# A change to a kernel

A Trainium2 kernel in Tile. Each change is traced through the code before it is run; then its result is given, and at the end why.

## The inputs

From the reference program:

~~~python
D_MODEL = 1024
BATCH = 1
SEQ = 512
DEPTH = 2
HEAD_DIM = 64
N_A_LAYERS = DEPTH // 2
N_B_LAYERS = DEPTH - N_A_LAYERS
MEM_LEN = 256
MEM_HEADS = 4
MEM_W = MEM_HEADS * HEAD_DIM
RWKV_HEADS = (D_MODEL - MEM_W) // HEAD_DIM
RWKV_W = RWKV_HEADS * HEAD_DIM
DECAY_LORA = 64
AAA_LORA = 64
GATE_LORA = 128
RWKV_SHIFT_W = 3 * RWKV_W + DECAY_LORA + AAA_LORA + GATE_LORA
A_IN_W = RWKV_SHIFT_W + MEM_W
DIL_GROUPS = ((128, 1), (512, 4), (2048, 16))
DIL_GROUP_HEADS = 4
DIL_HEADS = len(DIL_GROUPS) * DIL_GROUP_HEADS
DIL_W = DIL_HEADS * HEAD_DIM
DIL_OUT_W = DIL_GROUP_HEADS * HEAD_DIM
BLOCK = 128
NUM_BUCKETS = 32
MAX_DISTANCE = 2048
D_FF = 2816
NORM_EPS = 1e-6
LNX_EPS = 64e-5
NEG_INF = -1e30
kernel_name = 'yoco_rwkv7_dilated_macaron_hybrid'
~~~

The reference program's inputs, by name, type and shape:

~~~text
x: float32 [1, 512, 1024]
mem: float32 [1, 256, 1024]
ffn_pre_norm: float32 [2, 1024]
ffn_pre_w_in: float32 [2, 1024, 5632]
ffn_pre_w_out: float32 [2, 2816, 1024]
mix_norm: float32 [2, 1024]
ffn_post_norm: float32 [2, 1024]
ffn_post_w_in: float32 [2, 1024, 5632]
ffn_post_w_out: float32 [2, 2816, 1024]
mem_norm: float32 [2, 1024]
mem_w_kv: float32 [2, 1024, 512]
mem_q_norm: float32 [2, 64]
mem_k_norm: float32 [2, 64]
a_w_in: float32 [1, 1024, 2816]
a_shift_mu: float32 [1, 2560]
a_w0: float32 [1, 768]
a_w_up: float32 [1, 64, 768]
a_a0: float32 [1, 768]
a_a_up: float32 [1, 64, 768]
a_g_up: float32 [1, 128, 768]
a_kk_scale: float32 [1, 768]
a_k_a: float32 [1, 768]
a_r_k: float32 [1, 12, 64]
a_lnx_g: float32 [1, 768]
a_lnx_b: float32 [1, 768]
a_w_out: float32 [1, 1024, 1024]
b_w_q: float32 [1, 1024, 1024]
b_q_norm: float32 [1, 64]
b_w_out: float32 [1, 512, 1024]
kv_norm: float32 [1024]
kv_w: float32 [1024, 1536]
kv_k_norm: float32 [64]
rel_bias: float32 [32, 12]
~~~

## The kernel

This version passes the check below. Parts that the changes do not touch are left out, as marked.

~~~python
import math
from contextlib import ExitStack
import numpy as np
import concourse.bass as bass
import concourse.tile as tile
from concourse import mybir
from concourse._compat import with_exitstack
F32 = mybir.dt.float32
F32R = mybir.dt.float32r
AF = mybir.ActivationFunctionType
ALU = mybir.AluOpType
AX = mybir.AxisListType
PSUM = bass.MemoryType.PSUM
P = 128
T = 512
D = 1024
KD = D // P
FF = 2816
NF = FF // P
HD = 64
NPAIR = 6
MEM = 256
C = 64
WB = 4
NCH = T // C
DIL = 4
# ... lines 27 to 39 left out
def constants():
    f = np.float32
    i = np.arange(P)
    same = (i[:, None] // HD == i[None, :] // HD).astype(f)
# ... lines 44 to 49 left out
    first = ((s // 2 == t // 2) & (s % 2 == 0) & (t % 2 == 1)).astype(f)
    ident = np.eye(P, dtype=f)
# ... lines 52 to 69 left out
def tiles_of(w):
    k, f = w.shape
    return np.ascontiguousarray(w.reshape(k // P, P, f // P, P).transpose(2, 1, 0, 3))
def swapped(n):
    return np.arange(n).reshape(-1, 2, HD)[:, ::-1].reshape(-1)
def pack(x, mem, ffn_pre_norm, ffn_pre_w_in, ffn_pre_w_out, mix_norm, ffn_post_norm, ffn_post_w_in,
         ffn_post_w_out, mem_norm, mem_w_kv, mem_q_norm, mem_k_norm, a_w_in, a_shift_mu, a_w0, a_w_up,
         a_a0, a_a_up, a_g_up, a_kk_scale, a_k_a, a_r_k, a_lnx_g, a_lnx_b, a_w_out, b_w_q, b_q_norm,
         b_w_out, kv_norm, kv_w, kv_k_norm, rel_bias):
    a = {}
    a["xT"] = x[0].T.reshape(KD, P, T).transpose(1, 0, 2)
    a["memT"] = mem[0].T.reshape(KD, P, MEM).transpose(1, 0, 2)
    sw = swapped(768)
    order = np.concatenate([np.arange(2304, 2560)] + [
        np.concatenate([768 + j * P + np.arange(P), j * P + np.arange(P), 1536 + sw[j * P:(j + 1) * P]])
        for j in range(NPAIR)] + [np.arange(2560, 2816)])
    for l in range(2):
        a[f"w1_{l}0"] = tiles_of(ffn_pre_w_in[l])
        a[f"w2_{l}0"] = tiles_of(ffn_pre_w_out[l])
        a[f"w1_{l}1"] = tiles_of(ffn_post_w_in[l])
        a[f"w2_{l}1"] = tiles_of(ffn_post_w_out[l])
        a[f"wmem_{l}"] = tiles_of(mem_w_kv[l])
# ... lines 92 to 98 stand in the diff
    a["rel"] = rel_bias
    vec = []
    def col(v):
        vec.append(np.asarray(v).reshape(-1, P))
        return sum(x.shape[0] for x in vec) - vec[-1].shape[0]
    at = {}
    for l in range(2):
        at[f"g{l}0"], at[f"g{l}m"], at[f"g{l}1"] = col(ffn_pre_norm[l]), col(mix_norm[l]), col(ffn_post_norm[l])
        at[f"gmem{l}"] = col(mem_norm[l])
        at[f"mq{l}"], at[f"mk{l}"] = col(np.tile(mem_q_norm[l], 2)), col(np.tile(mem_k_norm[l], 2))
    at["gkv"] = col(kv_norm)
    at["kvk"], at["bq"] = col(np.tile(kv_k_norm, 2)), col(np.tile(b_q_norm[0], 2))
    at["mu"] = col(a_shift_mu[0][order[:2560]])
# ... lines 112 to 118 left out
SLOTS = {"AR": 2, "MA": 2, "MB": 2, "krv": 6}
# ... lines 120 to 129 left out
class Operand:
    def __init__(self, net, gain, square=True, n=T, pool=None, tags=("uh", "ul")):
        self.net, self.gain, self.square, self.n = net, gain, square, n
        self.pool, self.tags = pool or net.xp, tags
        self.parts, self.acc = [], None
    def add(self, x):
        net, nc, n = self.net, self.net.nc, self.n
        j = len(self.parts)
        h = self.pool.tile([P, n], F32R, tag=self.tags[0], bufs=KD, name=net.nm(self.tags[0]))
        l = self.pool.tile([P, n], F32R, tag=self.tags[1], bufs=KD, name=net.nm(self.tags[1]))
        net.split_into(h, l, x, net.v(self.gain, j))
        self.parts.append((h, l))
        if self.square:
            sq = net.xp.tile([P, T], F32, tag="sq", bufs=3, name=net.nm("sq"))[:, :n]
            nc.scalar.activation(sq, x, AF.Square)
# ... lines 145 to 154 stand in the diff
def weave(strands):
    now = 0.0
    live = [[0.0, s] for s in strands]
    while live:
        ready = [x for x in live if x[0] <= now] or [min(live, key=lambda x: x[0])]
        cur = ready[0]
        now = max(now, cur[0])
        try:
            busy, lag = next(cur[1])
        except StopIteration:
            live.remove(cur)
            continue
        now += busy
        cur[0] = now + lag
def until(test):
    n = 0
    while not test():
        n += 1
        assert n < 100000, "a strand waits for ever"
        yield 0.0, 0.3
def run(gen):
    for _ in gen:
        pass
class Net:
    def __init__(self, tc, ctx, ap, at):
        self.tc, self.nc, self.ap, self.at = tc, tc.nc, ap, at
        self.cp = ctx.enter_context(tc.tile_pool(name="const", bufs=1))
        self.wp = ctx.enter_context(tc.tile_pool(name="weights", bufs=2))
        self.xp = ctx.enter_context(tc.tile_pool(name="state", bufs=1))
        self.n = 0
        self.split = 0
    def nm(self, s):
        self.n += 1
        return f"{s}_{self.n}"
# ... lines 189 to 196 left out
    def load_constants(self):
# ... lines 198 to 201 left out
        off = 0
        for n, w in zip(CONST_N, CONST_W):
            setattr(self, n, t[:, off:off + w])
            off += w
    def v(self, name, j=0):
        c = self.at[name] + j
        return self.vec[:, c:c + 1]
# ... lines 209 to 214 stand in the diff
        lo = self.wp.tile([P, WB, P], F32R, tag="wlo", bufs=4, name=self.nm("wlo"))[:, :nb]
        nc.scalar.activation(hi, raw, AF.Copy)
        self.split += 1
        eng = nc.vector if self.split % 2 and not self.busy_vector else nc.gpsimd
# ... lines 219 to 224 stand in the diff
        for c in range(0, nk, WB):
            for ps, src in jobs:
                blocks = sorted(order[c:c + WB])
                assert blocks[-1] - blocks[0] == len(blocks) - 1
                hi, lo = self.weight(src[:, blocks[0]:blocks[-1] + 1])
                for i, k in enumerate(order[c:c + WB]):
                    xh, xl = mov[k]
                    w = k - blocks[0]
                    first, last = c + i == 0, c + i == nk - 1
                    self.nc.tensor.matmul(ps, hi[:, w], xh, start=first, stop=False)
                    self.nc.tensor.matmul(ps, hi[:, w], xl, start=False, stop=False)
                    self.nc.tensor.matmul(ps, lo[:, w], xh, start=False, stop=last)
                    yield (3 * 0.216 if ps.shape[-1] > 256 else 3 * 0.109), 0.0
    def split_into(self, hi, lo, src, gain=None):
        nc = self.nc
        if gain is None:
            nc.scalar.activation(hi, src, AF.Copy)
            nc.vector.tensor_tensor(lo, src, hi.bitcast(F32), op=ALU.subtract)
# ... lines 243 to 263 stand in the diff
            hp = ctx.enter_context(tc.tile_pool(name=self.nm("ffn"), bufs=2, reuse_waits="tile"))
# ... lines 265 to 281 stand in the diff
                hl = hp.tile([P, T], F32R, tag="hl", bufs=NF, name=self.nm("hl"))
                self.split_into(hh, hl, hm)
                h.append((hh, hl))
# ... lines 285 to 306 stand in the diff
            yield from self.dense([(ps, self.ap[f"wmem_{layer}"][j])], u.parts)
            t = tmp()
            nc.vector.tensor_tensor(t, ps, r, op=ALU.mult)
            if j < 2:
                yield from self.head_norm(kh[:, j], t, self.v(f"mk{layer}"), tmp, bank, MEM)
            else:
                yield 0.0, 1.0
                tp = bank("sc")[:, :MEM]
                for b in range(2):
                    nc.tensor.transpose(tp[:, b * P:(b + 1) * P], t[:, b * P:(b + 1) * P], self.ident)
                nc.scalar.activation(vt[:, :, (j - 2) * P:(j - 1) * P], tp.rearrange("p (b u) -> p b u", u=P), AF.Copy)
                yield 0.22, 0.0
    def head_norm(self, out, t, gain, tmp, bank, n):
        nc = self.nc
        sq = tmp()
        nc.scalar.activation(sq, t, AF.Square)
        yield 0.0, 0.9
        ps = bank("sc")[:, :n]
        nc.tensor.matmul(ps, self.same, sq, start=True, stop=True)
        nc.scalar.activation(sq, ps, AF.Sqrt, bias=self.eps, scale=1.0 / HD)
        yield n * 0.00168, 1.0
        yield from self.invert(sq)
        nc.vector.scalar_tensor_tensor(out, t, gain, sq, op0=ALU.mult, op1=ALU.mult)
        yield 0.0, 0.8
    def invert(self, t):
# ... lines 332 to 381 stand in the diff
            pool = ctx.enter_context(tc.tile_pool(name="mixa", bufs=1, reuse_waits="tile"))
            pp = ctx.enter_context(tc.tile_pool(name="psa", bufs=2, space=PSUM, reuse_waits="tile"))
            def bank(tag, shape=(P, T)):
                return pp.tile(list(shape), F32, tag=tag, bufs=BANKS[tag], name=self.nm(tag))
            self.bank, self.pool, self.tmps, self.probs = bank, pool, 8, ("krv", 6)
            self.reset = pool.tile([P, T], F32, name="reset")
# ... lines 388 to 393 left out
            def derived(name, m, b=None):
                t = pool.tile([P, NPAIR], F32, name=self.nm(name))
                src = self.vec[:, self.at[name]:self.at[name] + NPAIR]
# ... lines 397 to 401 left out
            self.cols = dict(hw0=derived("w0", 0.5), ha0=derived("a0", 0.5), nkks=derived("kks", -1.0),
                             hka=derived("ka", 0.5), oka=derived("ka", -0.5, 1.0))
            om = [self.big("y", 8) for _ in range(2)]
            self.lo, self.gl = pool.tile([P, T], F32, name="lo"), pool.tile([P, T], F32, name="gl")
            q, rr = [], []
            self.lora = {}
            self.krv = [None] * NPAIR
            self.made = [None] * NPAIR
            self.solved = {}
            ys = []
            def shifted(ps, m, out):
                p = pool.tile([P, T + 1], F32, tag="pshift", bufs=2, name=self.nm("p"))
                nc.gpsimd.memset(p[:, 0:1], 0.0)
                nc.vector.tensor_tensor(p[:, 1:], ps, rr[0], op=ALU.mult)
                d = self.tmp()
# ... lines 417 to 425 stand in the diff
                nc.scalar.activation(self.gl, self.gl, AF.Tanh, scale=0.5)
                nc.vector.tensor_scalar(self.gl, self.gl, 0.5, 0.5, op0=ALU.mult, op1=ALU.add)
                for j in range(NPAIR):
                    yield from until(lambda: j < 2 or self.made[j - 2])
                    self.lora[j] = pool.tile([P, 2, P], F32, tag="lora", bufs=3, name=self.nm("lora"))
                    nc.sync.dma_start(self.lora[j][:, 0], self.ap["lo_up"][:, j * P:(j + 1) * P])
                    nc.sync.dma_start(self.lora[j][:, 1], self.ap["g_up"][:, j * P:(j + 1) * P])
                    tiles = []
                    for i in range(3):
                        ps = bank("mm")
                        yield from self.dense([(ps, w[2 + 3 * j + i])], u.parts)
                        t = self.big("krv", 6)
                        shifted(ps, 2 + 3 * j + i, t)
                        tiles.append(t)
                    self.krv[j] = tiles
                for i in range(2):
                    ps = bank("mm")
                    yield from self.dense([(ps, w[20 + i])], u.parts)
                    yield from until(lambda: self.made[NPAIR - 2])
# ... lines 445 to 453 stand in the diff
                    yield from self.rwkv_prepare(j)
            def scan(e):
                for j in range(NPAIR):
                    yield from until(lambda: self.made[j])
                    yield from self.rwkv_solve(j, e)
            def finish():
                for j in range(NPAIR):
                    yield from until(lambda: self.made[j])
# ... lines 462 to 477 stand in the diff
    def tmp(self):
        return self.big("tmp", self.tmps)
    def turned(self, src):
        ps = self.bank("sc", (P, 4, P))
        for b in range(4):
            self.nc.tensor.transpose(ps[:, b], src(b), self.ident)
        return ps
    def rwkv_prepare(self, j):
# ... lines 486 to 488 left out
        k, r, v = self.krv[j]
        lora = self.lora[j]
        zw = self.bank("sc")
        pe.matmul(zw, lora[:HD, 0], self.lo[:HD], start=True, stop=True)
        lw = self.tmp()
        act.activation(lw, zw, AF.Tanh, bias=col["hw0"], scale=0.5)
# ... lines 495 to 499 left out
        act.activation(ta, za, AF.Tanh, bias=col["ha0"], scale=0.5)
        yield 0.86, 0.6
        sq = self.tmp()
        act.activation(sq, k, AF.Square, scale=col["nkks"])
# ... lines 504 to 506 left out
        E = self.big("E", 2, (P, NCH, C + 1))
# ... lines 508 to 511 left out
        act.activation(Ei, L, AF.Exp, scale=-1.0)
        ss = self.bank("sc")
        pe.matmul(ss, self.same, sq, start=True, stop=True)
# ... lines 515 to 522 left out
        AR = self.big("AR", 2, (P, 4, 2, P))
# ... lines 524 to 542 left out
        ps = self.turned(lambda b: v[:, b * P:(b + 1) * P])
        vt = self.big("vt", 2, (P, 4, P))
# ... lines 545 to 552 left out
    def rwkv_solve(self, j, e):
# ... lines 554 to 556 left out
        AR, beta, kappa, vt = d["AR"], d["beta"], d["kappa"], d["vt"]
        mine, vals = own(e), own(1 - e)
        MA, MB = self.big("MA", SLOTS["MA"], (P, 4, 2, P)), self.big("MB", SLOTS["MB"], (P, 4, 2, P))
        for b in range(4):
            ps = self.bank("sc")
            pe.matmul(ps[:, :256], beta[mine, b * P:(b + 1) * P], AR[mine, b], start=True, stop=True,
                      skip_group_check=True)
            pe.matmul(ps[:, 256:], kappa[mine, b * P:(b + 1) * P], AR[mine, b], start=True, stop=True,
                      skip_group_check=True)
# ... lines 566 to 571 left out
        ps = self.bank("sc", (P, 4, P))
# ... lines 573 to 578 left out
        gp.tensor_tensor(TT, TT, wide(self.ident), op=ALU.add)
        yield 0.0, 2.8
        for lv in LEVELS:
# ... lines 582 to 588 left out
            X = self.big("tx", 3, (P, 4, P))
# ... lines 590 to 596 left out
        ps = self.bank("sc", (P, 4, P))
# ... lines 598 to 601 left out
        ps = self.bank("sc", (P, 4, P))
# ... lines 603 to 608 left out
    def rwkv_finish(self, j, y):
# ... lines 610 to 612 left out
        E, AR, vt, bv = d["E"], d["AR"], d["vt"], d["bv"]
# ... lines 614 to 620 left out
        py, G = [None] * 2, [None] * 2
        pt = self.big("pt")
        G = self.big("G", 1, (P, NCH, HD))
        H = self.big("H", 1, (P, NCH, HD))
        for e in range(2):
            yield from until(lambda: (j, e) in self.solved)
            wu, MB = self.solved[j, e]
# ... lines 628 to 630 left out
            for b in range(4):
                pe.matmul(ps[:, b * P:(b + 1) * P], wu[:, b], MB[:, b, 0], start=b == 0, stop=False,
                          skip_group_check=True)
# ... lines 634 to 636 left out
            for b in range(4):
                pe.matmul(ps[vals, b * P:(b + 1) * P], vt[:, b, vals], MB[:, b, 1], start=False, stop=False,
                          skip_group_check=True)
            yield 0.87, 0.0
            gps = self.bank("sc", (P, NCH, HD))
            for b in range(4):
                pe.matmul(gps[mine, 2 * b:2 * b + 2], wu[:, b, mine], tb[:, b, :, mine], start=True, stop=True,
                          skip_group_check=True)
# ... lines 645 to 648 left out
            for c in range(NCH - 1):
                pe.matmul(z[:, c], tb[:, c // 2, c % 2, mine], wu[:, c // 2, vals], start=c == 0, stop=False,
                          skip_group_check=True)
                pe.matmul(z[:, c], tk[:, c // 2, c % 2, mine], vt[:, c // 2, vals], start=False, stop=False,
                          skip_group_check=True)
                if c % 3 == 2:
                    yield 0.67, 0.0
        for c in range(1, NCH):
            for e in range(2):
                mine, vals = own(e), own(1 - e)
                z = py[e][mine].rearrange("p (c u) -> p c u", u=HD)
                if c > 1:
                    pe.matmul(z[:, c - 1], G[mine, c - 1], H[mine, c - 1], start=False, stop=False,
                              skip_group_check=True)
# ... lines 663 to 674 left out
        pe.matmul(mean, self.same, y0, start=True, stop=True)
        vec.scalar_tensor_tensor(y0, mean, -1.0 / HD, y0, op0=ALU.mult, op1=ALU.add)
        sq = self.tmp()
        act.activation(sq, y0, AF.Square)
        yield 0.86, 1.8
        var = self.bank("sc")
        pe.matmul(var, self.same, sq, start=True, stop=True)
        act.activation(sq, var, AF.Sqrt, bias=self.epsx, scale=1.0 / HD)
        yield 0.86, 2.2
        yield from self.invert(sq)
        vec.scalar_tensor_tensor(y0, y0, self.v("lg", j), sq, op0=ALU.mult, op1=ALU.mult)
        yield 0.0, 0.7
        vec.scalar_tensor_tensor(y0, y0, self.v("lb", j), bv, op0=ALU.add, op1=ALU.add)
        g = self.bank("sc")
        pe.matmul(g, self.lora[j][:, 1], self.gl, start=True, stop=True)
# ... lines 690 to 702 stand in the diff
        rel = pool.tile([32, 12], F32, tag="rel", bufs=1, name="rel")
        nc.sync.dma_start(rel, self.ap["rel"])
        hot = pool.tile([32, n], F32, tag="hot", bufs=1, name="hot")
        nc.sync.dma_start(hot, self.ap["hot"])
        neg = pool.tile([12, n], F32, tag="neg", bufs=1, name="neg")
        nc.sync.dma_start(neg, self.ap["neg"])
        for c in range(0, n, T):
            w = min(T, n - c)
            ps = bank("sc")[:12, :w]
            nc.tensor.matmul(ps, rel, hot[:, c:c + w], start=True, stop=True)
            nc.vector.tensor_tensor(neg[:, c:c + w], neg[:, c:c + w], ps, op=ALU.add)
            yield 0.86, 0.0
        nc.sync.dma_start(rows, neg)
# ... lines 716 to 722 stand in the diff
            pool = ctx.enter_context(tc.tile_pool(name="mixb", bufs=1, reuse_waits="tile"))
            pp = ctx.enter_context(tc.tile_pool(name="psb", bufs=2, space=PSUM, reuse_waits="tile"))
            def bank(tag, shape=(P, T)):
                return pp.tile(list(shape), F32, tag=tag, bufs=BANKS[tag], name=self.nm(tag))
            self.bank, self.pool, self.tmps, self.probs = bank, pool, 7, ("mpr", 2)
            bias = pool.tile([P, 4, 9, P], F32, name="bias")
            base = bdram[0:1, 0:1, 0:1]
            for j in range(4):
                nc.sync.dma_start(bias[:, j], bass.AP(tensor=base.tensor, offset=base.offset + j * 9 * 256 + 127,
                                                      ap=[[36 * 256 - 1, P], [256, 9], [1, P]]))
            ukv = Operand(self, "gkv", square=False, pool=pool, tags=("kvh", "kvl"))
            for j in range(KD):
                x = self.tmp()
                nc.sync.dma_start(x, kvin[:, j])
                ukv.add(x)
            gain = pool.tile([P, 1], F32, name="qgain")
            nc.vector.tensor_scalar(gain, self.v("bq"), 0.125, None, op0=ALU.mult)
            kh = pool.tile([P, 6, T], F32, name="kh")
# ... lines 741 to 754 stand in the diff
            later = []
            def projections():
                for s in range(2):
                    for m in (s, 2 + s, 4 + s):
                        for kind in "kvq":
                            yield from until(lambda: len(later) < 3)
                            yield from project(kind, m)
                for m in (6, 7):
                    yield from project("q", m)
            def settle():
                n = 0
                while n < 20:
                    yield from until(lambda: later)
                    kind, m, t = later.pop(0)
                    n += 1
                    if kind == "v":
                        yield 0.0, 0.5
                        ps = self.turned(lambda b: t[:, b * P:(b + 1) * P])
                        nc.scalar.activation(vt[:, :, m * P:(m + 1) * P], ps, AF.Copy)
                        yield 0.44, 0.5
                    elif kind == "k":
                        yield from self.head_norm(kh[:, m], t, self.v("kvk"), self.tmp, bank, T)
                    elif m < 6:
# ... lines 778 to 787 stand in the diff
                        ps1 = bank("sc", (P, 2, P))
                        for g in range(2):
                            m = 2 * (g + 1) + j // 2
                            nc.tensor.matmul(ps1[:, g], q[m][rows, qs], kh[rows, m, qs], start=True, stop=True,
                                             skip_group_check=True)
                        s = pool.tile([P, 6, P], F32, tag="prob", bufs=3, name=self.nm("prob"))
                        nc.vector.tensor_tensor(s[:, :4], ps0.rearrange("p (k u) -> p k u", u=P),
                                                bias[:, j, 3 - t:7 - t], op=ALU.add)
                        nc.vector.tensor_tensor(s[:, 4:], ps1, bias[:, j, 7:], op=ALU.add)
                        yield 1.3, 1.4
                        sf = s.rearrange("p k u -> p (k u)")
                        mx = pool.tile([P, 1], F32, tag="dmx", bufs=4, name=self.nm("dmx"))
                        nc.vector.tensor_reduce(mx, sf, axis=AX.X, op=ALU.max)
                        nc.vector.tensor_scalar(mx, mx, -1.0, None, op0=ALU.mult)
                        yield 0.0, 1.2
                        sm = pool.tile([P, 1], F32, tag="dsm", bufs=4, name=self.nm("dsm"))
                        nc.scalar.activation(sf, sf, AF.Exp, bias=mx, accum_out=sm)
                        nc.vector.reciprocal(sm, sm)
                        yield 0.0, 1.4
                        nc.vector.tensor_scalar(sf, sf, sm, None, op0=ALU.mult)
                        yield 0.0, 0.7
                        pt = pool.tile([P, 6, P], F32, tag="probT", bufs=2, name=self.nm("probT"))
                        for k0, k1 in ((0, 4), (4, 6)):
                            ps = bank("sc", (P, 4, P))
                            for k in range(k0, k1):
# ... lines 813 to 843 stand in the diff
        op = Operand(net, "g00")
        for j in range(KD):
# ... lines 846 to 868 stand in the diff
    from concourse.bass_utils import run_bass_kernel_spmd
    arrays, at = pack(**{k: np.asarray(v) for k, v in inputs.items()})
    nc = bacc.Bacc("TRN2", target_bir_lowering=False, num_devices=1, dynamic_dma_scratch_size=1024)
    ap = {n: nc.dram_tensor(n, a.shape, mybir.dt.from_np(a.dtype), kind="ExternalInput").ap()
          for n, a in arrays.items()}
    out = nc.dram_tensor("outT", (P, KD, T), F32, kind="ExternalOutput").ap()
# ... lines 875 to 877 left out
    got = np.asarray(got).reshape(P, KD, DIL, P).transpose(3, 2, 1, 0).reshape(T, D)
    return np.ascontiguousarray(got)[None]
~~~

## The check

Each version is built for the chip and then run in the instruction-level simulator with its race detector on. The run must end, and the outputs must be finite and agree with the reference within bounds. A version can fail by a data race, a semaphore race, a deadlock, NaN or inf, wrong values, a read of memory that it has not written, or a refusal by the build. The simulator fills memory that was never written with NaN and refuses most reads of bytes that still belong to an earlier tile. Tile gives a tile its slot at its first write; tiles of one tag take their slots in the order in which the code first writes them, while other ready work may be reordered; a deadlock over slots is found when the kernel is built. The race detector takes semaphore waits and drains, with what follows from them, as order. Queue order serves between TensorE's matmuls and transposes, except in the row-tile case below; on another engine it does not order a compute instruction's write after an earlier compute instruction's read, whatever the distance. It also counts as data races, when nothing orders them, two engines on one PSUM bank and 32-partition quadrant, reads included; two matmuls from different row tiles of one tiling mode into one bank and quadrant; and two Pool instructions in which different Q7 cores both read or both write the same 16 partitions, the cores being counted from each operand's start partition. A wait on an engine's compute instruction covers its earlier compute instructions. Most reads of SBUF or PSUM bytes last written under another tensor's name are refused, padding included.

## Change 1, to the kernel above

~~~diff
--- before.py
+++ after.py
@@ -92,7 +92,7 @@
     a["wa_in"] = tiles_of(a_w_in[0][:, order])
     a["wa_out"] = tiles_of(a_w_out[0][np.concatenate([sw, np.arange(768, 1024)])])
     a["wb_q"] = tiles_of(b_w_q[0])
-    a["wb_out"] = tiles_of(b_w_out[0])
+    a["wb_out"] = tiles_of(b_w_out[0][np.r_[0:128, 256:512, 128:256]])
     a["w_kv"] = tiles_of(kv_w)
     a["lo_up"] = np.concatenate([a_w_up[0], a_a_up[0]], 0)
     a["g_up"] = a_g_up[0][:, sw]
@@ -145,10 +145,10 @@
             if j:
                 nc.vector.tensor_tensor(sq, sq, self.acc, op=ALU.add)
             self.acc = sq
-    def rstd(self, ps, tag="rstd"):
+    def rstd(self, ps):
         net, nc, n = self.net, self.net.nc, self.n
         nc.tensor.matmul(ps[:, :n], net.ones, self.acc, start=True, stop=True)
-        r = net.xp.tile([P, T], F32, tag=tag, bufs=1, name=net.nm(tag))[:, :n]
+        r = net.xp.tile([P, T], F32, tag="rstd", bufs=3, name=net.nm("rstd"))[:, :n]
         nc.scalar.activation(r, ps[:, :n], AF.Sqrt, bias=net.eps, scale=1.0 / D)
         nc.vector.reciprocal(r, r)
         return r
@@ -209,6 +209,8 @@
     def weight(self, src):
         nc = self.nc
         nb = src.shape[1]
+        if self.ready:
+            return self.ready.pop(0)
         raw = self.wp.tile([P, WB, P], F32, tag="raw", bufs=6, name=self.nm("raw"))[:, :nb]
         nc.sync.dma_start(raw, src)
         hi = self.wp.tile([P, WB, P], F32R, tag="whi", bufs=4, name=self.nm("whi"))[:, :nb]
@@ -219,6 +221,7 @@
         eng.tensor_tensor(lo, raw, hi.bitcast(F32), op=ALU.subtract)
         return hi, lo
     busy_vector = False
+    ready = ()
     def dense(self, jobs, mov, order=None):
         nk = jobs[0][1].shape[1]
         order = order or list(range(nk))
@@ -243,21 +246,22 @@
         else:
             nc.scalar.activation(hi, src, AF.Copy, scale=gain)
             nc.vector.scalar_tensor_tensor(lo, src, gain, hi.bitcast(F32), op0=ALU.mult, op1=ALU.subtract)
-    def add_state(self, xin, j, ps, scale, nexts, dst, permute=False):
+    def add_state(self, xin, j, ps, nexts, dst, scale=None, permute=False):
         nc = self.nc
         old = self.xp.tile([P, T], F32, tag="xin", bufs=2, name=self.nm("xin"))
         nc.sync.dma_start(old, xin[:, j])
         x = self.xp.tile([P, T], F32, tag="x", bufs=2, name=self.nm("x"))
-        if permute:
-            view = lambda t: t.rearrange("p (i r) -> p r i", r=DIL)
-            nc.vector.scalar_tensor_tensor(
-                x.rearrange("p (r i) -> p r i", r=DIL), view(ps), scale, view(old), op0=ALU.mult, op1=ALU.add)
+        if scale is None:
+            nc.vector.tensor_tensor(x, ps, old, op=ALU.add)
         else:
-            nc.vector.scalar_tensor_tensor(x, ps, scale, old, op0=ALU.mult, op1=ALU.add)
+            view = (lambda t: t.rearrange("p (i r) -> p r i", r=DIL)) if permute else (lambda t: t)
+            out = x.rearrange("p (r i) -> p r i", r=DIL) if permute else x
+            nc.vector.scalar_tensor_tensor(out, view(ps), 0.5, view(scale), op0=ALU.mult, op1=ALU.mult)
+            nc.vector.tensor_tensor(out, out, view(old), op=ALU.add)
         for op in nexts:
             op.add(x)
         nc.sync.dma_start(dst[:, j], x)
-    def ffn(self, xin, which, u, nexts, dst, permute=False, rtag="rstd", extra=None):
+    def ffn(self, xin, which, u, nexts, dst, permute=False, before=None, after=None):
         nc, tc = self.nc, self.tc
         w1, w2 = self.ap[f"w1_{which}"], self.ap[f"w2_{which}"]
         with ExitStack() as ctx:
@@ -265,17 +269,16 @@
             pp = ctx.enter_context(tc.tile_pool(name=self.nm("ffnps"), bufs=8, space=PSUM, reuse_waits="tile"))
             def bank():
                 return pp.tile([P, T], F32, tag="mm", name=self.nm("fps"))
-            r = None
+            r = u.rstd(bank())
             h = []
             for m in range(NF):
+                if m == 2 and before:
+                    run(before(hp, lambda tag: bank()))
                 g, up = bank(), bank()
                 run(self.dense([(g, w1[m]), (up, w1[NF + m])], u.parts))
-                if m == 0:
-                    r = u.rstd(bank(), rtag)
                 gs = hp.tile([P, T], F32, tag="gs", name=self.nm("gs"))
                 nc.vector.tensor_tensor(gs, g, r, op=ALU.mult)
                 nc.scalar.activation(gs, gs, AF.Silu)
-                nc.gpsimd.tensor_tensor(gs, gs, r, op=ALU.mult)
                 hm = hp.tile([P, T], F32, tag="hm", name=self.nm("hm"))
                 nc.vector.tensor_tensor(hm, up, gs, op=ALU.mult)
                 hh = hp.tile([P, T], F32R, tag="hh", bufs=NF, name=self.nm("hh"))
@@ -285,22 +288,25 @@
             for j in range(KD):
                 ps = bank()
                 run(self.dense([(ps, w2[j])], h))
-                self.add_state(xin, j, ps, 0.5, nexts, dst, permute)
-            if extra:
-                run(extra(hp, lambda tag: bank()))
+                self.add_state(xin, j, ps, nexts, dst, r, permute)
+            if after:
+                run(after(hp, lambda tag: bank()))
         return r
-    def memory_kv(self, layer, pool, bank, out):
+    def memory_operand(self, layer, pool, bank, to):
         nc = self.nc
         u = Operand(self, f"gmem{layer}", n=MEM, pool=pool, tags=("mh", "ml"))
-        def tmp():
-            return pool.tile([P, MEM], F32, tag="mt", bufs=3, name=self.nm("mtmp"))
         for j in range(KD):
-            x = tmp()
+            x = pool.tile([P, MEM], F32, tag="mt", bufs=3, name=self.nm("mem"))
             nc.sync.dma_start(x, self.ap["memT"][:, j])
             u.add(x)
             yield 0.0, 1.0
-        r = u.rstd(bank("mm"), "rmem")
+        to.extend([u, u.rstd(bank("mm"))])
         yield 0.43, 0.0
+    def memory_kv(self, layer, pool, bank, operand, out):
+        nc = self.nc
+        def tmp():
+            return pool.tile([P, MEM], F32, tag="mt", bufs=3, name=self.nm("mtmp"))
+        u, r = operand
         kh, vt = out
         for j in range(4):
             ps = bank("mm")[:, :MEM]
@@ -332,50 +338,51 @@
         for c in range(0, t.shape[-1], P):
             self.nc.vector.reciprocal(t[:, c:c + P], t[:, c:c + P])
             yield 0.0, 0.9
-    def memory_attention(self, q, layer, kv, pool, bank, outs):
+    def memory_attention(self, e, q, qn, layer, kv, pool, bank, outs):
         nc = self.nc
         kh, vt = kv
+        t = self.tmp()
+        yield from self.head_norm(t, q[e], self.v(f"mq{layer}"), self.tmp, bank, T)
+        qn[e] = t
         for j in range(2):
-            qn = self.tmp()
-            yield from self.head_norm(qn, q[j], self.v(f"mq{layer}"), self.tmp, bank, T)
-            for e in range(2):
-                rows = slice(e * HD, (e + 1) * HD)
-                pr = [self.big(*self.probs, (P, 2, MEM)) for _ in range(2)]
-                mx = pool.tile([P, 4], F32, tag="mx", bufs=4, name=self.nm("mx"))
-                sm = pool.tile([P, 4], F32, tag="sm", bufs=4, name=self.nm("sm"))
-                for h in range(2):
-                    lg = bank("sc", (P, 2, MEM))
-                    for i in range(2):
-                        b = 2 * h + i
-                        nc.tensor.matmul(lg[:, i], qn[rows, b * P:(b + 1) * P], kh[rows, j], start=True, stop=True,
-                                         skip_group_check=True)
-                    nc.vector.tensor_reduce(mx[:, 2 * h:2 * h + 2], lg, axis=AX.X, op=ALU.max)
-                    nc.vector.tensor_scalar(mx[:, 2 * h:2 * h + 2], mx[:, 2 * h:2 * h + 2], -0.125, None, op0=ALU.mult)
-                    for i in range(2):
-                        b = 2 * h + i
-                        nc.scalar.activation(pr[h][:, i], lg[:, i], AF.Exp, bias=mx[:, b:b + 1], scale=0.125,
-                                             accum_out=sm[:, b:b + 1])
-                    yield 0.86, 1.5
-                nc.vector.reciprocal(sm, sm)
+            yield from until(lambda: j in qn)
+            rows = slice(e * HD, (e + 1) * HD)
+            pr = [self.big(*self.probs, (P, 2, MEM)) for _ in range(2)]
+            mx = pool.tile([P, 4], F32, tag="mx", bufs=4, name=self.nm("mx"))
+            sm = pool.tile([P, 4], F32, tag="sm", bufs=4, name=self.nm("sm"))
+            for h in range(2):
+                lg = bank("sc", (P, 2, MEM))
+                for i in range(2):
+                    b = 2 * h + i
+                    nc.tensor.matmul(lg[:, i], qn[j][rows, b * P:(b + 1) * P], kh[rows, j], start=True, stop=True,
+                                     skip_group_check=True)
+                nc.vector.tensor_reduce(mx[:, 2 * h:2 * h + 2], lg, axis=AX.X, op=ALU.max)
+                nc.vector.tensor_scalar(mx[:, 2 * h:2 * h + 2], mx[:, 2 * h:2 * h + 2], -0.125, None, op0=ALU.mult)
+                for i in range(2):
+                    b = 2 * h + i
+                    nc.scalar.activation(pr[h][:, i], lg[:, i], AF.Exp, bias=mx[:, b:b + 1], scale=0.125,
+                                         accum_out=sm[:, b:b + 1])
+                yield 0.86, 1.5
+            nc.vector.reciprocal(sm, sm)
+            for b in range(4):
+                nc.vector.tensor_scalar(pr[b // 2][:, b % 2], pr[b // 2][:, b % 2], sm[:, b:b + 1], None, op0=ALU.mult)
+                yield 0.0, 0.4
+            pts = []
+            for k in range(2):
+                pt = bank("sc")
                 for b in range(4):
-                    nc.vector.tensor_scalar(pr[b // 2][:, b % 2], pr[b // 2][:, b % 2], sm[:, b:b + 1], None, op0=ALU.mult)
-                    yield 0.0, 0.4
-                pts = []
-                for k in range(2):
-                    pt = bank("sc")
-                    for b in range(4):
-                        nc.tensor.transpose(pt[:, b * P:(b + 1) * P], pr[b // 2][:, b % 2, k * P:(k + 1) * P], self.ident)
-                    ptb = self.tmp()
-                    nc.scalar.activation(ptb, pt, AF.Copy)
-                    pts.append(ptb)
-                    yield 0.44, 0.5
-                po = bank("sc")
-                for k in range(2):
-                    nc.tensor.matmul(po[rows], vt[:, k, j * P + e * HD:j * P + (e + 1) * HD], pts[k],
-                                     start=k == 0, stop=k == 1, skip_group_check=True)
-                nc.scalar.activation(outs[j][rows], po[rows], AF.Copy)
-                yield 1.72, 0.5
-    def mixer_a(self, xin, u, kv, nexts, dst):
+                    nc.tensor.transpose(pt[:, b * P:(b + 1) * P], pr[b // 2][:, b % 2, k * P:(k + 1) * P], self.ident)
+                ptb = self.tmp()
+                nc.scalar.activation(ptb, pt, AF.Copy)
+                pts.append(ptb)
+                yield 0.44, 0.5
+            po = bank("sc")
+            for k in range(2):
+                nc.tensor.matmul(po[rows], vt[:, k, j * P + e * HD:j * P + (e + 1) * HD], pts[k],
+                                 start=k == 0, stop=k == 1, skip_group_check=True)
+            nc.scalar.activation(outs[j][rows], po[rows], AF.Copy)
+            yield 1.72, 0.5
+    def mixer_a(self, xin, u, kv, mid, nexts, dst):
         nc, tc = self.nc, self.tc
         w = self.ap["wa_in"]
         with ExitStack() as ctx:
@@ -417,9 +424,9 @@
                 nc.gpsimd.tensor_tensor(d, p[:, :T], p[:, 1:], op=ALU.subtract)
                 nc.vector.scalar_tensor_tensor(out, d, self.v("mu", m), p[:, 1:], op0=ALU.mult, op1=ALU.add)
             def projections():
+                rr.append(u.rstd(bank("sc")))
                 ps = [bank("mm"), bank("mm")]
                 yield from self.dense([(ps[0], w[0]), (ps[1], w[1])], u.parts)
-                rr.append(u.rstd(bank("sc")))
                 shifted(ps[0], 0, self.lo)
                 nc.scalar.activation(self.lo[:HD], self.lo[:HD], AF.Tanh)
                 shifted(ps[1], 1, self.gl)
@@ -445,9 +452,10 @@
                     t = self.big("krv", 6)
                     nc.vector.tensor_tensor(t, ps, rr[0], op=ALU.mult)
                     q.append(t)
-            def memory():
+            qn = {}
+            def memory(e):
                 yield from until(lambda: len(q) == 2 and self.made[NPAIR - 1])
-                yield from self.memory_attention(q, 0, kv, pool, bank, om)
+                yield from self.memory_attention(e, q, qn, 0, kv, pool, bank, om)
             def prepare():
                 for j in range(NPAIR):
                     yield from until(lambda: self.krv[j] and (j < 2 or len(ys) > j - 2))
@@ -462,16 +470,21 @@
                     y = self.big("y", 8)
                     yield from self.rwkv_finish(j, y)
                     ys.append(y)
+            def first_pass():
+                yield from until(lambda: len(ys) == NPAIR - 1)
+                parts = [tuple(self.xp.tile([P, T], F32R, tag=t, bufs=KD, name=self.nm(t)) for t in ("uh", "ul"))
+                         for _ in ys]
+                for p, y in zip(parts, ys[:]):
+                    self.split_into(*p, y)
+                    yield 0.0, 0.6
+                yield from self.project_out(xin, parts, 0, "wa_out", bank, [], mid)
             self.busy_vector = True
-            weave([finish(), scan(0), scan(1), prepare(), memory(), projections()])
-            pairs = [self.big(t, SLOTS[t], (P, 2, T), F32R) for t in ("AR", "AR", "MA", "MA", "MB", "MB")]
-            pairs = [(t[:, 0], t[:, 1]) for t in pairs]
-            pairs += [tuple(self.big("krv", 6, dtype=F32R) for _ in range(2)) for _ in range(2)]
-            src = [ys[0], ys[1], ys[2], ys[3], ys[4], om[0], om[1], ys[5]]
-            for (h, l), y in zip(pairs, src):
-                self.split_into(h, l, y)
-            parts = pairs[:5] + [pairs[7]] + pairs[5:7]
-            self.project_out(xin, parts, [0, 1, 2, 3, 4, 6, 7, 5], "wa_out", bank, nexts, dst)
+            weave([finish(), scan(0), scan(1), prepare(), memory(0), memory(1), projections(), first_pass()])
+            pairs = [self.big(t, SLOTS[t], (P, 2, T), F32R) for t in ("AR", "MA", "MB")]
+            parts = [(t[:, 0], t[:, 1]) for t in pairs]
+            for p, y in zip(parts, (ys[5], om[0], om[1])):
+                self.split_into(*p, y)
+            run(self.project_out(mid, parts, 5, "wa_out", bank, nexts, dst))
             self.busy_vector = False
     def big(self, tag, bufs=1, shape=(P, T), dtype=F32):
         return self.pool.tile(list(shape), dtype, tag=tag, bufs=bufs, name=self.nm(tag))
@@ -690,13 +703,13 @@
         yield 0.86, 0.2
         vec.tensor_tensor(y, g, y0, op=ALU.mult)
         yield 0.0, 0.7
-    def project_out(self, xin, parts, order, wname, bank, nexts, dst):
+    def project_out(self, xin, parts, first, wname, bank, nexts, dst):
         w = self.ap[wname]
         for j in range(0, KD, 2):
             ps = [bank("mm") for _ in range(2)]
-            run(self.dense([(ps[i], w[j + i]) for i in range(2)], parts, order))
+            yield from self.dense([(ps[i], w[j + i][:, first:first + len(parts)]) for i in range(2)], parts)
             for i in range(2):
-                self.add_state(xin, j + i, ps[i], 1.0, nexts, dst)
+                self.add_state(xin, j + i, ps[i], nexts, dst)
     def bias_rows(self, rows, dst, pool, bank):
         nc = self.nc
         n = 9 * 256
@@ -716,7 +729,7 @@
         for h, v, n in [x for j in range(4) for x in ((j, 0, 7), (4 + j, 7, 1), (8 + j, 8, 1))]:
             nc.sync.dma_start(dst[:, h % 4, v * 256:(v + n) * 256],
                               rows[h:h + 1, v * 256:(v + n) * 256].broadcast_to([P, n * 256]))
-    def mixer_b(self, xin, u, rkv, kvin, kv, bdram, nexts, dst):
+    def mixer_b(self, xin, u, rkv, kvin, kv, bdram, mid, nexts, dst):
         nc, tc = self.nc, self.tc
         wq, wkv = self.ap["wb_q"], self.ap["w_kv"]
         with ExitStack() as ctx:
@@ -741,14 +754,12 @@
             vt = pool.tile([P, 4, 768], F32, name="vt")
             q = [pool.tile([P, T], F32, name=self.nm("qn")) for _ in range(8)]
             om = [pool.tile([P, T], F32, name=self.nm("yb")) for _ in range(4)]
-            rr = []
+            rr = [u.rstd(bank("sc"))]
             done = set()
             def project(kind, m):
                 ps = bank("mm")
                 src, par = (wq[m], u.parts) if kind == "q" else (wkv[m + 6 * (kind == "v")], ukv.parts)
                 yield from self.dense([(ps, src)], par)
-                if kind == "q" and not rr:
-                    rr.append(u.rstd(bank("sc")))
                 t = q[m] if kind == "q" and m >= 6 else self.tmp()
                 nc.vector.tensor_tensor(t, ps, rr[0] if kind == "q" else rkv, op=ALU.mult)
                 later.append((kind, m, t))
@@ -778,10 +789,11 @@
                         yield from self.head_norm(q[m], t, gain, self.tmp, bank, T)
                     done.add((kind, m))
             def dilated(par):
-                for j in range(4):
+                for unit in range(par, 16, 3):
+                    j, t = unit // 4, unit % 4
                     yield from until(lambda: all((k, 2 * g + j // 2) in done for k in "kvq" for g in range(3)))
                     rows = own(j % 2)
-                    for t in range(par, 4, 2):
+                    if True:
                         qs = slice(t * P, (t + 1) * P)
                         ps0 = bank("sc")
                         nc.tensor.matmul(ps0, q[j // 2][rows, qs], kh[rows, j // 2], start=True, stop=True)
@@ -813,31 +825,39 @@
                                 nc.tensor.transpose(ps[:, k - k0], s[:, k], self.ident)
                             nc.scalar.activation(pt[:, k0:k1], ps[:, :k1 - k0], AF.Copy)
                         yield 0.66, 0.8
-                        if t == par:
-                            po = bank("py")
+                        po = bank("py")
                         for k in range(6):
                             h = (max(k - 3, 0) * 4 + j) * HD
                             nc.tensor.matmul(po[rows, qs], vt[:, k if k < 4 else t, h:h + HD], pt[:, k],
                                              start=k == 0, stop=k == 5, skip_group_check=True)
                         nc.scalar.activation(om[j // 2][rows, qs], po[rows, qs], AF.Copy)
+                        finished.append(unit)
                         yield 1.3, 0.0
-            def memory():
+            finished, remembered = [], []
+            qn = {}
+            def memory(e):
                 yield from until(lambda: ("q", 6) in done and ("q", 7) in done)
-                yield from self.memory_attention(q[6:], 1, kv, pool, bank, om[2:])
+                yield from self.memory_attention(e, q[6:], qn, 1, kv, pool, bank, om[2:])
+                remembered.append(e)
+            def operands(ks):
+                out = []
+                for k in ks:
+                    out.append(tuple(pool.tile([P, T], F32R, tag=t, bufs=KD, name=self.nm(t)) for t in ("kvh", "kvl")))
+                    self.split_into(*out[-1], om[k])
+                return out
+            def first_pass():
+                yield from until(lambda: all(x in finished for x in range(8)) and len(remembered) == 2)
+                yield from self.project_out(xin, operands([0, 2, 3]), 0, "wb_out", bank, [], mid)
             self.busy_vector = True
-            weave([dilated(0), dilated(1), settle(), memory(), projections()])
-            parts = [tuple(pool.tile([P, T], F32R, tag=t, bufs=KD, name=self.nm(t)) for t in ("kvh", "kvl"))
-                     for _ in range(4)]
-            for k in (2, 3, 0, 1):
-                self.split_into(*parts[k], om[k])
-            self.project_out(xin, parts, [2, 3, 0, 1], "wb_out", bank, nexts, dst)
+            weave([dilated(0), dilated(1), dilated(2), settle(), memory(0), memory(1), projections(), first_pass()])
+            run(self.project_out(mid, operands([1]), 3, "wb_out", bank, nexts, dst))
             self.busy_vector = False
 def trunk(tc, at, ap, out):
     nc = tc.nc
     with ExitStack() as ctx:
         net = Net(tc, ctx, ap, at)
         dram = ctx.enter_context(tc.tile_pool(name="scratch", bufs=1, space=bass.MemoryType.DRAM))
-        xd = [dram.tile([P, KD, T], F32, name=f"xd{i}") for i in range(5)]
+        xd = [dram.tile([P, KD, T], F32, name=f"xd{i}") for i in range(7)]
         rdram = dram.tile([12, 9 * 256], F32, name="rdram")
         bdram = dram.tile([P, 4, 9 * 256], F32, name="bdram")
         net.load_vectors()
@@ -846,23 +866,27 @@
             x = net.xp.tile([P, T], F32, tag="x", bufs=2, name=net.nm("x"))
             nc.sync.dma_start(x, ap["xT"][:, j])
             op.add(x)
+            if j == 0:
+                net.ready = [net.weight(ap["w1_00"][m][:, :WB]) for m in (0, NF)]
         net.load_constants()
         def memory(layer):
             kv = [net.xp.tile([P, 2, MEM], F32, tag="memkv", bufs=2, name=net.nm("memkv")) for _ in range(2)]
-            return kv, lambda pool, bank: net.memory_kv(layer, pool, bank, kv)
+            operand = []
+            return kv, dict(before=lambda pool, bank: net.memory_operand(layer, pool, bank, operand),
+                            after=lambda pool, bank: net.memory_kv(layer, pool, bank, operand, kv))
         nxt = Operand(net, "g0m")
         kv, extra = memory(0)
-        net.ffn(ap["xT"], "00", op, [nxt], xd[0], extra=extra)
+        net.ffn(ap["xT"], "00", op, [nxt], xd[0], **extra)
         op, nxt = nxt, Operand(net, "g01")
-        net.mixer_a(xd[0], op, kv, [nxt], xd[1])
+        net.mixer_a(xd[0], op, kv, xd[5], [nxt], xd[1])
         op, nxt = nxt, Operand(net, "g10")
         net.ffn(xd[1], "01", op, [nxt], xd[2], permute=True,
-                extra=lambda pool, bank: net.bias_rows(rdram, bdram, pool, bank))
+                after=lambda pool, bank: net.bias_rows(rdram, bdram, pool, bank))
         op, nxt = nxt, Operand(net, "g1m")
         kv, extra = memory(1)
-        rkv = net.ffn(xd[2], "10", op, [nxt], xd[3], rtag="rstd0", extra=extra)
+        rkv = net.ffn(xd[2], "10", op, [nxt], xd[3], **extra)
         op, nxt = nxt, Operand(net, "g11")
-        net.mixer_b(xd[3], op, rkv, xd[2], kv, bdram, [nxt], xd[4])
+        net.mixer_b(xd[3], op, rkv, xd[2], kv, bdram, xd[6], [nxt], xd[4])
         net.ffn(xd[4], "11", nxt, [], out)
 def kernel(**inputs):
     import concourse.bacc as bacc
~~~

### Trace

1. Diff, in order.
 - `wb_out` rows become 0:128, 256:512, 128:256.
 - `rstd` uses one tag "rstd", bufs=3, in place of three tags.
 - `weight` may pop from `ready`.
 - `add_state` takes `scale` as a tile and multiplies by 0.5.
 - `ffn` calls `rstd` first, drops `gs*r`, and gains `before`/`after`.
 - `memory_kv` is split into `memory_operand` and `memory_kv`.
 - `memory_attention` becomes two strands e=0,1 sharing `qn`, with probability tiles from `self.probs`.
 - `mixer_a` gets an early `rstd`, two memory strands, and `first_pass` into `mid`; its second pass uses AR/MA/MB.
 - `project_out` becomes a generator over a block range.
 - `mixer_b` gets three dilated strands, two memory strands, `first_pass`, and an early `rstd`.
 - `trunk` has 7 `xd` DRAM tiles, preloads two weights and passes new arguments.

2. Weight row orders. In `mixer_b` the first pass uses `operands([0, 2, 3])` on blocks 0..2, which hold rows 0:128, 256:384 and 384:512: om0, om2, om3. The second uses om1 with block 3, rows 128:256. In `mixer_a`, blocks 0..4 go to ys0..4, and `first=5` takes ys5, om0, om1 with blocks 5, 6, 7. `dense` with nk=5 loads 0..3, then 4:5. All blocks match.

3. Preloaded weights. Could the comprehension pop its own list? `ready` is `()` until the assignment, so both calls load. The first `dense` asks for `w1[0]` blocks 0..3, then `w1[NF]` blocks 0..3, which is the list order; afterwards `[]` is falsy. Only two of four whi slots are held. Closed.

4. Feed-forward scale. `hm = up * silu(g*r)` lacks the second r. `add_state` computes `ps*0.5*r + old`. r depends on the token column and is equal on all partitions, and the w2 contraction is over features, so r factors out. With `permute`, ps, r and old all go through the same view. ps is the only PSUM input of that VectorE instruction; the Trainium skill allows one (PSUM page). Closed.

5. "rstd" with 3 slots. First writes: ffn00, memory 0, mixer_a, ffn01, ffn10 (rkv), memory 1, mixer_b, ffn11. At most rkv, a memory one and one other are live together. The "sq" ring of 3: the memory operand now runs at m=2, after `u.rstd` read `u.acc`, and its own acc is consumed at its end. The next operand's acc begins only in the w2 loop. No cycle.

6. Memory split. `before` fills `operand` with [u, r] at m=2, and `after` unpacks it. Tags "mh", "ml" and "mt" stay in `hp` with the same shapes. Order is by trace order and every byte is written first.

7. First pass in `mixer_a`. It starts at `len(ys) == 5`, and its uh/ul tiles take slots of `u.parts`, whose last readers are the q projections. Those wait only on `made[4]`, well before pair 4 is finished. `nxt.add` then takes 3 remaining u slots and the released ones. The "y" tag holds 2+6=8 of 8. `mid` is a Tile DRAM tile, written by `dst[:, j]` and read by `xin[:, j]` later, so the dependency is tracked.

8. Probability tiles in `mixer_a`: `self.probs = ("krv", 6)`. Two strands hold 2 each, 4, and the two q tiles add 2: 6 of 6. The k, r, v tiles of pair 5 belong to a pair already marked in `made[5]`. The printed lines show no excess.

9. Probability tiles in `mixer_b`: `self.probs = ("mpr", 2)`, which no hunk changes. Each strand does `pr = [self.big(*self.probs, (P, 2, MEM)) for _ in range(2)]`, so two strands want four tiles from two slots. Is that only a wait, or a cycle? The first writes are the Exp activations: `pr[0]` at h=0, then `yield 0.86, 1.5`, then `pr[1]` at h=1. If e=0 and e=1 alternate:
 - e=0 writes pr[0], slot 0.
 - e=1 writes pr[0], slot 1.
 - e=0 wants pr[1] and needs a release.

10. What releases slot 0? Its last readers are the transposes, after `tensor_scalar(pr[b // 2]..., sm[:, b:b + 1])`. Those follow `nc.vector.reciprocal(sm, sm)`, which reads all four columns of sm, and columns 2 and 3 come from the `accum_out` of the Exp that writes pr[1]. So slot 0 waits for e=0's pr[1], and slot 1 likewise for e=1's pr[1]. Both wait for a third slot. Reordering of ready work does not break this, since it is a data dependency. In the earlier code one generator took the pairs one after another.

11. Does `weave` alternate them? Both strands leave `until` when q6 and q7 are done. They run the same `head_norm`: yields (0, 0.9), (0.86, 1.0), four of (0, 0.9), then (0, 0.8). The 0.86 busy step sets e=1 about 0.86 behind e=0. At time s, e=0 writes pr[0] and wakes at s+0.86+1.5 = s+2.36. Strand e=1 wakes near s+0.86 and `0 in qn` already holds, so it writes its pr[0] there. Only dilated strands consuming 1.5 or more in that gap would let e=0 reach h=1 first. A dilated unit ends with 1.3 busy and its next begins with 1.3, so that is possible but not the ordinary case. Even then j=1 must stay apart too.

12. Remaining `mixer_b` places. A `probT` tile (bufs=2) is written in one step and freed by the next without another `probT`; three strands only wait. `prob` has 3 slots for 3 strands. Units 0..7 cover j=0,1, which is all of om0. The kvh slots are free, since q6 and q7 are projected last. With 7 tmp slots, the tiles that cannot progress are two qn and one ptb per strand, 4 in all. These close.

13. Forecast: the arithmetic, weight order, DRAM hand-off and rstd slots appear sound. The fault met first is the "mpr" tag: two interleaved strands each hold one of two slots and need a second before releasing. That would be found as a slot deadlock at build. The remaining doubt is the strand timing around the dilated work.

Verdict before the run: it deadlocks (chance of passing: 17 in 100).

### Result

The version deadlocked.

~~~text
DeadlockException: Deadlock detected!
Tile xin_3480_15413 (needed by I-15414, InstDMACopy from kernel.py::252) is waiting for a slot of tag 'xin' of pool 'state' (bufs=2); all of that tag's slots are held by xin_3468_15371, xin_3470_15376.
Tile whi_3487_15427 (needed by I-15429, InstActivation from kernel.py::218) is waiting for a slot of tag 'whi' of pool 'weights' (bufs=4); all of that tag's slots are held by whi_3463_15343, whi_3466_15358, whi_3475_15385, whi_3478_15400.
Tile raw_3530_15556 (needed by I-15557, InstDMACopy from kernel.py::215) is waiting for a slot of tag 'raw' of pool 'weights' (bufs=6); all of that tag's slots are held by raw_3486_15425, raw_3489_15440, raw_3498_15467, raw_3501_15482, raw_3512_15513, raw_3515_15522.
Tile mm_3472_15381 (needed by I-15389, InstMatmult from kernel.py::237) is waiting for a slot of tag 'mm' of pool 'psb' (bufs=2); all of that tag's slots are held by mm_3460_15339, mm_3461_15340.
Tile mpr_3391_15080 (needed by I-15116, InstActivation from kernel.py::363) is waiting for a slot of tag 'mpr' of pool 'mixb' (bufs=2); all of that tag's slots are held by mpr_3390_15079, mpr_3397_15097.
If the tiles on a line above must be live at the same time, raise bufs= for their tag or give some of them another tag.
  line 899, in kernel: with tile.TileContext(nc) as tc:
~~~

## Trying a fix

Steps 9 and 10 found this fault: mpr_3390 and mpr_3397 are the two strands' first probability tiles, and mpr_3391 is the second tile of the first strand, wanted by Exp I-15116. Four slots are needed; "kvh" has eight, idle after the k and v projections.

~~~diff
--- before.py
+++ after.py
@@ -738,5 +738,5 @@
             def bank(tag, shape=(P, T)):
                 return pp.tile(list(shape), F32, tag=tag, bufs=BANKS[tag], name=self.nm(tag))
-            self.bank, self.pool, self.tmps, self.probs = bank, pool, 7, ("mpr", 2)
+            self.bank, self.pool, self.tmps, self.probs = bank, pool, 7, ("kvh", KD)
             bias = pool.tile([P, 4, 9, P], F32, name="bias")
             base = bdram[0:1, 0:1, 0:1]
~~~

Both strands together hold four probability tiles of 2 KiB per partition, and "kvh" offers eight slots of that size. The last readers of `ukv.parts` precede q6 and q7, and the operands of `first_pass` come after both strands, so no cycle appears. Space shrinks by the two "mpr" slots. What remains is a fault hidden behind the deadlock: two qn and four ptb tiles need six of seven "tmp" slots, and races were not yet checked. Chance of passing: 85 in 100.

The patched version passed the check.

The pass confirms the cause and that seven "tmp" slots suffice. "Four slots are needed" was too strong: four let both strands hold both tiles at once, while the cycle of steps 9 and 10 is already open with a third slot. The patched version was not run on a chip. The patch cures the fault for the check: each strand can hold both its tiles, and both strands stay interleaved. No part of the change is given up. The probability tiles now share a ring with `ukv.parts` and the tiles of `operands`, so they wait for the k and v projections to release their slots; `until` already places the code of `memory` after those projections. The printed lines show no other place to mend.

## Why change 1 failed

The deciding rule comes from the stated check: Tile gives a tile its slot at its first write, and tiles of one tag are first written in code order. When every slot of a tag is held by a tile whose release depends on a later first write of the same tag, that closes a cycle. The lines for "mm", "whi" and "xin" follow from it: they belong to the projection of `first_pass`, whose matmuls need `om[2]` and `om[3]` from the two memory strands. Before the change, one generator took the pairs in turn, so `("mpr", 2)` sufficed.

On a chip. The build stops while the instructions are being ordered, so no program exists and nothing reaches a chip.

The trace in hindsight. The trace's forecast was right, by the right cause. Steps 9 and 10 decided it and hold; step 11 supported them with the `weave` times (s+0.86 against s+2.36). The result settles step 11's open doubt: in the build the other strand's first tile did come before the waiting strand's second, though the message does not print for which `j`. Step 4 rested on the left-out `ones` (r equal on all partitions), step 8 on left-out lines of `rwkv_prepare`. The pass of the patched version bears out both, and with them what step 12 found of `prob`, `probT` and the seven tmp slots.

To carry over. When one generator is split into strands that interleave, multiply by the number of strands the tiles each holds before it can release any, and compare with `bufs` of every shared tag, including tags set on lines the change leaves alone, such as `self.probs`. A smaller `bufs` is not yet a deadlock: it becomes one when the strands together fill every slot while each still needs another before it can release any.
